# A change to a kernel

A Trainium2 kernel in raw Bass for eight cores. Each change is traced through the code before it is run; then its result is given, and at the end why.

## The inputs

From the reference program:

~~~python
D_MODEL = 2048
BATCH = 1
SEQ = 512
DEPTH = 1
HEAD_DIM = 128
N_Q_HEADS = 8
N_KV_HEADS = 2
GQA_GROUP = N_Q_HEADS // N_KV_HEADS
ATTN_WIDTH = N_Q_HEADS * HEAD_DIM
KV_WIDTH = N_KV_HEADS * HEAD_DIM
WINDOW = 128
BLOCK = 128
N_BUCKETS = 32
MAX_DISTANCE = 128
HY_WIDTH = D_MODEL - ATTN_WIDTH
HY_ORDER = 2
SHORT_CONV = 3
POS_BANDS = 16
POS_EMB = 1 + 2 * POS_BANDS
FILTER_HIDDEN = 64
FAST_DECAY_PCT = 0.3
SLOW_DECAY_PCT = 1.5
DECAY_TARGET = 1e-2
MIX_WIDTH = ATTN_WIDTH + HY_WIDTH
IN_COLS = ATTN_WIDTH + 2 * KV_WIDTH + (HY_ORDER + 1) * HY_WIDTH
NORM_GROUP = 128
N_KEYS = 128
N_EXPERTS = N_KEYS * N_KEYS
PEER_HEADS = 8
PEER_QDIM = 256
PEER_QHALF = PEER_QDIM // 2
PEER_TOPK = 16
PEER_CHUNK = 128
NEG = -1e30
kernel_name = "hymba_swa_hyena_peer_deepnorm"
_drawn_inputs = setup_inputs
def setup_inputs(seed: int = 0) -> dict:
    key = jax.random.key(seed)
    ks = iter(jax.random.split(key, 40))
    beta = (8.0 * DEPTH) ** (-0.25)
    def nrm(shape, scale):
        return jax.random.normal(next(ks), shape, jnp.float32) * scale
    L = DEPTH
    return {
        "x": nrm((BATCH, SEQ, D_MODEL), 1.0),
        "ln0_g": 1.0 + nrm((D_MODEL,), 0.02),
        "ln0_b": nrm((D_MODEL,), 0.02),
        "rel_bias": nrm((N_BUCKETS, N_Q_HEADS), 0.5),
        "w_in": nrm((L, D_MODEL, IN_COLS), D_MODEL ** -0.5),
        "sink": nrm((L, N_Q_HEADS), 0.5),
        "conv_w": nrm((L, SHORT_CONV, (HY_ORDER + 1) * HY_WIDTH), 0.6),
        "conv_b": nrm((L, (HY_ORDER + 1) * HY_WIDTH), 0.02),
        "f_w1": nrm((L, POS_EMB, FILTER_HIDDEN), POS_EMB ** -0.5),
        "f_b1": nrm((L, FILTER_HIDDEN), 0.1),
        "f_freq1": 1.0 + nrm((L, FILTER_HIDDEN), 0.1),
        "f_w2": nrm((L, FILTER_HIDDEN, FILTER_HIDDEN), FILTER_HIDDEN ** -0.5),
        "f_b2": nrm((L, FILTER_HIDDEN), 0.1),
        "f_freq2": 1.0 + nrm((L, FILTER_HIDDEN), 0.1),
        "f_w3": nrm((L, FILTER_HIDDEN, HY_ORDER * 2 * HY_WIDTH), FILTER_HIDDEN ** -0.5),
        "hy_bias": nrm((L, HY_ORDER, HY_WIDTH), 0.1),
        "mix_norm_g": 1.0 + nrm((L, MIX_WIDTH), 0.02),
        "w_out": nrm((L, MIX_WIDTH, D_MODEL), beta * MIX_WIDTH ** -0.5),
        "ln1_g": 1.0 + nrm((L, D_MODEL), 0.02),
        "ln1_b": nrm((L, D_MODEL), 0.02),
        "peer_wq": nrm((L, D_MODEL, PEER_HEADS * PEER_QDIM), D_MODEL ** -0.5),
        "peer_subkeys": nrm((L, 2, N_KEYS, PEER_QHALF), PEER_QHALF ** -0.5),
        "peer_u": nrm((L, N_EXPERTS, D_MODEL), D_MODEL ** -0.5),
        "peer_v": nrm((L, N_EXPERTS, D_MODEL), beta),
        "ln2_g": 1.0 + nrm((L, D_MODEL), 0.02),
        "ln2_b": nrm((L, D_MODEL), 0.02),
    }
def setup_inputs(seed=0):
    import zlib
    import numpy as np
    out = dict(_drawn_inputs(seed))
    spreads = {}
    factors = {'sink': 64.0, 'ln2_g': 8.071, 'ln2_b': 7.757}
    for name, (base, spread) in spreads.items():
        noise = np.random.default_rng([zlib.crc32(name.encode()), seed]).standard_normal(out[name].shape)
        drawn = base * np.exp(spread * noise) if base else spread * noise
        out[name] = __import__('jax').numpy.asarray(drawn.astype(out[name].dtype))
    for name, factor in factors.items():
        out[name] = (out[name] * factor).astype(out[name].dtype)
    return out
~~~

## The kernel

This version passes the check below. Parts that the changes do not touch are left out, as marked.

~~~python
import math
from contextlib import ExitStack
import numpy as np
import concourse.bass as bass
from concourse import mybir
F32 = mybir.dt.float32
F32R = mybir.dt.float32r
U32 = mybir.dt.uint32
ALU = mybir.AluOpType
ACT = mybir.ActivationFunctionType
AX_X = mybir.AxisListType.X
CORES = 8
P = 128
D = 2048
T = 512
KC = D // P
TT = T // P
OWN = T // CORES
OWN_AT = 128
WIN = 320
NQ, NKV = 8, 2
PAIRS_Q = NQ // 2
HY = 1024
HC = HY // P
# ... lines 25 to 27 left out
NFILT = 64
PH, TOPK, NKEYS = 8, 16, 128
PICKS = PH // 2 * TOPK
HALF = 1024
WB = 2 * HALF
RAW = 4
# ... lines 34 to 41 left out
UNIT = 256
UNITS = 2 * HY // UNIT
KB = 1024
class Scope(ExitStack):
    def __init__(self, nc, at, prefix="", last=False):
        super().__init__()
        self.prefix, self.last = prefix, last
        self.nc, self.at, self.base = nc, int(at), -(-nc.sbuf_base // 64) * 64
    def sb(self, name, shape, dt=F32):
        tile = self.nc.alloc_sbuf_tensor_at(self.prefix + name, shape, dt, offset=self.base + self.at)
        self.at += -(-4 * math.prod(shape[1:]) // 64) * 64
        assert self.base + self.at <= self.nc.sbuf_usable_end, name
        return tile
    def ps(self, name, shape):
        return self.enter_context(self.nc.psum_tensor(self.prefix + name, shape, F32))
    def sem(self, name):
        sem = self.enter_context(self.nc.semaphore(self.prefix + name))
        if not self.last:
            self.callback(self.nc.sync.sem_clear, sem)
        return sem
class Chain:
    def __init__(self, engine, sem):
        self.engine, self.sem, self.links = engine, sem, 0
    def mark(self, ins):
        self.links += 1
        ins.then_inc(self.sem, 1)
        return self.links
    def link(self, ins):
        self.engine.wait_ge(self.sem, self.mark(ins))
def load_first_pieces(sp, raw, raw_landed, weights):
    for i in range(RAW):
        sp.dma_start(raw[:, i, :], weights[i // 2, :, i % 2, :]).then_inc(raw_landed[i], 16)
class WeightSplit:
    def __init__(self, s, name, raw, raw_landed, weights, split, n_blocks):
        self.raw, self.raw_landed, self.weights, self.split, self.n = raw, raw_landed, weights, split, n_blocks
        self.places = split.shape[1]
        self.hi_ready = s.sem(f"{name}_hi_ready")
        self.lo_ready = [s.sem(f"{name}_lo_ready{i}") for i in range(2)]
# ... lines 80 to 82 left out
    def part(self, i, which):
        return self.block(i // 2)[:, which, (i % 2) * HALF:(i % 2 + 1) * HALF]
    def load(self, sp, first, end):
        for i in range(first, end):
            sp.wait_ge(self.lo_ready[i % 2], (i - RAW) // 2 + 1)
            sp.dma_start(self.raw[:, i % RAW, :], self.weights[i // 2, :, i % 2, :]
                         ).then_inc(self.raw_landed[i % RAW], 16)
    def high(self, act, n):
# ... lines 91 to 94 left out
        for i in (2 * n, 2 * n + 1):
            act.wait_ge(self.raw_landed[i % RAW], 16 * (i // RAW + 1))
            act.activation(self.part(i, 0), self.raw[:, i % RAW, :], ACT.Copy).then_inc(self.hi_ready, 1)
    def low(self, engine, i):
        if i < 2 * self.n:
            engine.wait_ge(self.hi_ready, i + 1)
            engine.tensor_tensor(self.part(i, 1), self.raw[:, i % RAW, :], self.part(i, 0).bitcast(F32), ALU.subtract
                                 ).then_inc(self.lo_ready[i % 2], 1)
    def wait_block(self, pe, n):
        for half in range(2):
            pe.wait_ge(self.lo_ready[half], n + 1)
class GroupNorm:
    def __init__(self, s, small, name, groups, ready):
# ... lines 108 to 111 left out
        self.eps = small.sb(f"{name}_eps", [P, 1])
        self.eps_set = s.sem(f"{name}_eps_set")
        self.mixed = s.sem(f"{name}_mixed")
        self.squared = s.sem(f"{name}_squared")
        self.summed = s.sem(f"{name}_summed")
        self.rooted = s.sem(f"{name}_rms_ready")
    def set_eps(self, dve):
        dve.memset(self.eps[:, :], 1e-6).then_inc(self.eps_set, 1)
    def square(self, act, mix, i):
        act.wait_ge(self.mixed, i + 1)
        if i >= 1:
            act.wait_ge(self.summed, i)
        act.activation(self.squares[:, :], mix.rearrange("p k t -> p (k t)"), ACT.Square).then_inc(self.squared, 1)
    def sums(self, pe, out, ones, i):
        pe.wait_ge(self.squared, i + 1)
        pe.matmul(out, ones[:, :], self.squares[:, :], start=True, stop=True).then_inc(self.summed, 1)
    def root(self, act, sums, i):
        act.wait_ge(self.summed, i + 1)
        if i == 0:
            act.wait_ge(self.eps_set, 1)
        else:
            act.wait_ge(self.ready, i)
        act.activation(self.rms[:, :], sums, ACT.Sqrt, bias=self.eps[:, :], scale=1.0 / P).then_inc(self.rooted, 1)
    def normalise(self, dve, link, mix, i):
        dve.wait_ge(self.rooted, i + 1)
        link(dve.reciprocal(self.rms[:, :], self.rms[:, :]))
        link(dve.tensor_tensor(mix, mix, self.rms[:, :].rearrange("p (k t) -> p k t", t=OWN), ALU.mult))
class RowNorm:
    def __init__(self, s, small, name, rows):
        self.rows = rows
        self.stats = small.sb(f"{name}_stats", [P, 4, 6])
        self.mv = small.sb(f"{name}_meanvar", [P, 2])
        self.std = small.sb(f"{name}_std", [P, 1])
        self.rstd = small.sb(f"{name}_rstd", [P, 1])
        self.shift = small.sb(f"{name}_shift", [P, 1])
        self.eps = small.sb(f"{name}_eps", [P, 1])
        self.eps_set = s.sem(f"{name}_eps_set")
        self.var_ready = s.sem(f"{name}_var_ready")
        self.std_ready = s.sem(f"{name}_std_ready")
        self.ready = s.sem(f"{name}_scale_ready")
    def set_eps(self, dve):
        dve.memset(self.eps[:, :], 1e-5).then_inc(self.eps_set, 1)
    def quarter(self, dve, q, values):
        return dve.bn_stats(self.stats[0:self.rows, q, :], values)
    def variance(self, dve):
        n = self.rows
        dve.bn_aggr(self.mv[0:n, :], self.stats[0:n, :, :]).then_inc(self.var_ready, 1)
    def root(self, act):
        n = self.rows
        act.wait_ge(self.eps_set, 1)
        act.wait_ge(self.var_ready, 1)
        act.activation(self.std[0:n, :], self.mv[0:n, 1:2], ACT.Sqrt, bias=self.eps[0:n, :]).then_inc(self.std_ready, 1)
    def scale(self, dve, link):
        n = self.rows
        dve.wait_ge(self.std_ready, 1)
        link(dve.reciprocal(self.rstd[0:n, :], self.std[0:n, :]))
        dve.tensor_scalar(self.shift[0:n, :], self.mv[0:n, 0:1], self.rstd[0:n, :], -1.0, ALU.mult, ALU.mult
                          ).then_inc(self.ready, 1)
def keep_clock(pe, bank, ones, n):
# ... lines 171 to 197 stand in the diff
        X0 = early.sb("h0", [P, TT, D])
        n_pos = a["posT"].shape[0]
        rb = pre.sb("rel_bias_sb", [32, NQ])
        onehot = pre.sb("bucket_onehot_sb", [32, 512])
        mask = pre.sb("band_mask_sb", [NQ, 512])
        rows = pre.sb("bias_rows_sb", [NQ, 512])
        z = pre.sb("posT_sb", [n_pos, T])
        w1s = pre.sb("w1_sb", [n_pos, NFILT])
        w2s = pre.sb("w2_sb", [NFILT, P])
        cols = pre.sb("filter_cols", [P, 4])
# ... lines 208 to 231 stand in the diff
        turn_ps = s.ps("norm0_turned", [P, 512])
        misc_ps = s.ps("opening_acc", [P, 512])
        x_landed = [s.sem(f"x_landed{t}") for t in range(TT)]
# ... lines 235 to 251 stand in the diff
        rows_sb = s.sem("bias_rows_masked")
        rows_out = s.sem("bias_rows_stored")
        own_stored = s.sem("own_rows_stored")
# ... lines 255 to 260 stand in the diff
        hi_ready = s.sem("norm0_hi_ready")
# ... lines 262 to 273 stand in the diff
        block = s.enter_context(nc.Block())
        TASKS = opening_tasks()
        N_NET = 4
        MISC_BIAS, MISC_NORM = 3, 4
        def unit(u):
            return u % 2, u // 2 * UNIT
        def tokens(t):
            return slice(t // 2 + 2 * P * (t % 2), 2 * P * (t % 2 + 1), 2)
        @block.sync
        def _(sp):
            sp.dma_start(z[:, :], a["posT"]).then_inc(landed, 16)
            sp.dma_start(w1s[:, :], a["f_w1"]).then_inc(landed, 16)
            sp.dma_start(w2s[:, :], a["f_w2"]).then_inc(landed, 16)
            sp.dma_start(cols[:, :], a["filter_cols"]).then_inc(landed, 16)
            def load_x(t):
                sp.dma_start(X0[:, t, :], a["x"][t * P:(t + 1) * P, :]).then_inc(x_landed[t], 16)
# ... lines 290 to 299 stand in the diff
            sp.dma_start(ln_cols[:, :, :], a["ln0_cols"]).then_inc(ln_landed, 16)
            sp.dma_start(rb[:, :], a["rel_bias"]).then_inc(tables, 16)
# ... lines 302 to 324 stand in the diff
                    m = 2 * u + j
                    if m == 2 * UNITS - 1:
# ... lines 327 to 340 stand in the diff
        @block.tensor
        def _(pe):
            pe.wait_ge(landed, 16 * N_NET)
            for task, i in TASKS:
                if task == "hidden":
                    if i == 0:
                        pe.matmul(misc_ps[0:NFILT, :], w1s[:, :], z[:, :], start=True, stop=True).then_inc(misc_ready, 1)
                    else:
                        pe.wait_ge(sines, 1)
                        pe.matmul(misc_ps[:, :], w2s[:, :], hidden[0:NFILT, :], start=True, stop=True
                                  ).then_inc(misc_ready, 1)
                elif task == "bias":
                    pe.wait_ge(tables, 48)
                    pe.wait_ge(sines, 2)
                    pe.matmul(misc_ps[0:NQ, :], rb[:, :], onehot[:, :], start=True, stop=True).then_inc(misc_ready, 1)
                elif task == "taps":
                    u, t = i // TT, i % TT
                    if i == 0:
                        pe.wait_ge(hidden_split, 1)
                    if t == 0:
                        pe.wait_ge(w3_split, u + 1)
                    if i >= 2:
                        pe.wait_ge(decayed, i - 1)
                    out = taps_ps[:, i % 2, :]
                    pe.matmul(out, hidden_parts[:, tokens(t)], w3_hi[:, u % 2, :, :].rearrange("p d c -> p (d c)"),
                              start=True, stop=False)
                    pe.matmul(out, hidden_parts[0:NFILT, tokens(t)], w3_lo[:, u % 2, :, :].rearrange("p d c -> p (d c)"),
                              start=False, stop=True).then_inc(h_ready, 1)
                elif task == "norms":
                    if i == 0:
                        pe.wait_ge(rows_sb, 1)
# ... lines 372 to 392 stand in the diff
                        pe.wait_ge(norm_kept, u + 1)
                    part = 1 if task == "imag" else 0
                    at = part * 2 * P + j * P
                    for par in range(2):
                        for x in range(2):
                            mm = pe.matmul(piece_ps[:, i % 2, par, part * UNIT:(part + 1) * UNIT],
                                           dft[:, 2 * par + x, at:at + P], sums[:, u % 2, part, 2 * par + x, :],
                                           start=x == 0, stop=x == 1)
                    if task == "real":
                        mm.then_inc(pieces, 1)
                elif task == "turn":
                    t, q = i // 4, i % 4
                    pe.wait_ge(normed, i + 1)
                    if i >= 1:
                        pe.wait_ge(y_ready, i)
                    for k in range(4):
                        col = (4 * q + k) * P
                        mm = pe.transpose(turn_ps[:, k * P:(k + 1) * P], X0[:, t, col:col + P], consts["ident"][:, :])
                    mm.then_inc(turned, 1)
            keep_clock(pe, taps_ps[:, 0, :], consts["ones"], 12)
        @block.vector
        def _(dve):
            links = Chain(dve, chain)
            def sine_argument(i):
                dve.wait_ge(misc_ready, i + 1)
                n = NFILT * (i + 1)
                x, turn = arg[0:n, :], turns[0:n, :]
                links.link(dve.tensor_scalar(x, misc_ps[0:n, :], cols[0:n, 2 * i:2 * i + 1],
                                             cols[0:n, 2 * i + 1:2 * i + 2], ALU.add, ALU.mult))
                links.link(dve.tensor_scalar(turn, x, 0.5 / math.pi, ROUND_MAGIC, ALU.mult, ALU.add))
                links.link(dve.tensor_scalar(turn, turn, ROUND_MAGIC, None, ALU.subtract))
# ... lines 424 to 435 stand in the diff
                if task == "hidden":
                    sine_argument(i)
                elif task == "hidden_parts":
# ... lines 439 to 449 stand in the diff
                elif task == "stats":
                    t, q = i // 4, i % 4
                    if q == 0:
                        dve.wait_ge(x_landed[t], 16)
                    ins = dve.bn_stats(stats[:, t, q, :], X0[:, t, q * 512:(q + 1) * 512])
# ... lines 455 to 496 stand in the diff
                        dve.wait_ge(g_stored[i % 2], 16 * (i // 2))
# ... lines 498 to 531 stand in the diff
            for task, i in TASKS:
                if task == "hidden":
                    act.wait_ge(reduced, i + 1)
                    n = NFILT * (i + 1)
                    act.activation(hidden[0:n, :], arg[0:n, :], ACT.Sin).then_inc(sines, 1)
# ... lines 537 to 569 stand in the diff
                        act.wait_ge(combined, i)
                    act.activation(even[:, :, :], piece_ps[:, i % 2, 0, :].rearrange("p (a c) -> p a c", a=2),
                                   ACT.Copy).then_inc(even_kept, 1)
                elif task == "split":
                    act.wait_ge(decayed, TT * UNITS)
                    w.high(act, i)
                elif task == "turn":
# ... lines 577 to 580 left out
                    if i >= 2:
                        act.wait_ge(lo_ready, i - 1)
                    for k in range(4):
                        c = 4 * q + k
                        ins = act.activation(y_norm[:, i % 2, k, :], turn_ps[:, k * P:(k + 1) * P], ACT.Identity,
                                             scale=ln_cols[:, 0, c:c + 1], bias=ln_cols[:, 1, c:c + 1])
                    ins.then_inc(y_ready, 1)
                    act.wait_ge(y_ready, i + 1)
                    act.activation(xs[:, 0, 4 * q:4 * q + 4, t * P:(t + 1) * P], y_norm[:, i % 2, :, :], ACT.Copy
                                   ).then_inc(hi_ready, 1)
# ... lines 591 to 601 left out
def projection_tasks():
    after = {("hy", 0): [("values", 0), ("queries", 0)], ("hy", 1): [("scores", 0)], ("hy", 4): [("queries", 1)],
             ("hy", 10): [("x2_side", 0), ("attn_squares", 0)], ("hy", 11): [("attn_norm", 0)],
             ("hy", 13): [("x2_side", 1)]}
# ... lines 606 to 610 left out
    tasks = []
# ... lines 612 to 617 left out
def projection_stage(nc, at, w, xs, own, mixT, consts, bias, bias_landed, a, v_tok, x1_tok, x2,
                     rcol, gain, g_stored, hidden_at, bias_at, halves_at, attn_halves, conv_ahead):
    with Scope(nc, at) as s, Scope(nc, hidden_at) as dead, Scope(nc, bias_at) as after_bias, \
# ... lines 621 to 637 left out
        taps = s.sb("taps", [P, 3 * HC, 3])
# ... lines 639 to 821 left out
        def _(dve):
            links = Chain(dve, chain)
            def prepare():
# ... lines 825 to 827 left out
                norms = rcol[:, :, :].rearrange("p o c -> p (o c)")
# ... lines 829 to 918 left out
        def _(act):
# ... lines 920 to 922 left out
            for task, i in TASKS:
                if task == "block":
# ... lines 925 to 928 left out
                    elif kind == "hy":
                        if n >= RING:
                            act.wait_ge(conv_turned, n - RING + 1)
                        act.activation(conv[:, n % RING, :], acc[:, big_index(kind, n) % BANKS, :], ACT.Identity,
                                       scale=taps[:, n, 1:2], bias=tap_bias[:, n:n + 1]).then_inc(centre, 1)
# ... lines 934 to 987 left out
class LongConvs:
# ... lines 989 to 1032 left out
    def piece(self, pe, m):
# ... lines 1034 to 1039 left out
        for q in range(4):
            par, part = q // 2, q % 2
# ... lines 1042 to 1084 left out
    def combine(self, engine, m):
# ... lines 1086 to 1097 left out
class Mixing:
# ... lines 1099 to 1102 left out
        self.attn_halves, self.consts, self.gain = attn_halves, consts, gain
# ... lines 1104 to 1131 left out
    def sums(self, c):
# ... lines 1133 to 1135 left out
    def turn(self, pe, c):
# ... lines 1137 to 1178 left out
class SecondNorm:
    def __init__(self, s, small, mixing, acc, h1, hT, hT_split, h0_own, g0, b0, gain, bias, consts):
        self.mixing, self.acc, self.h1, self.hT, self.hT_split, self.consts = mixing, acc, h1, hT, hT_split, consts
        self.cols = small.sb("norm1_cols", [P, 2, KC])
        self.h0_own, self.g0, self.b0, self.gain, self.bias = h0_own, g0, b0, gain, bias
# ... lines 1184 to 1187 left out
        self.added = s.sem("residual_added")
# ... lines 1189 to 1194 left out
        self.hi_ready = s.sem("h1_turned_hi_ready")
        self.lo_ready = s.sem("h1_turned_lo_ready")
# ... lines 1197 to 1208 left out
    def residual(self, engine, half):
        engine.wait_ge(self.h0_landed, 64)
        ready = self.h0_gained[half]
        for x in range(2):
            part = self.h0_own[:, self.at(2 * half + x)]
            engine.tensor_tensor(part, part, self.g0[:, self.at(2 * half + x)], ALU.mult).then_inc(ready, 1)
        for x in range(2):
            part = self.h0_own[:, self.at(2 * half + x)]
# ... lines 1217 to 1231 left out
    def centre(self, dve, q):
        part = self.h1[:, self.at(q)]
# ... lines 1234 to 1240 left out
    def vector_second(self, dve):
# ... lines 1242 to 1247 left out
        for q in range(5):
            if q < 4:
                part = self.h1[:, self.at(q)]
                dve.tensor_tensor(part, part, self.gain[:, self.at(q)], ALU.mult).then_inc(self.gained, 1)
            if q >= 1:
                part = self.h1[:, self.at(q - 1)]
# ... lines 1254 to 1256 left out
    def scalar(self, act):
        self.norm.root(act)
        act.wait_ge(self.cols_landed, 16)
        for q in range(4):
            ks = slice(4 * q, 4 * q + 4)
            act.wait_ge(self.turned, q + 1)
            for x in range(4):
                k = 4 * q + x
                last = act.activation(self.hT[:, k, :], self.acc[:, (6 + q) % 8, x * OWN:(x + 1) * OWN], ACT.Identity,
                                      scale=self.cols[:, 0, k:k + 1], bias=self.cols[:, 1, k:k + 1])
# ... lines 1267 to 1269 left out
    def turn(self, pe):
# ... lines 1271 to 1280 left out
class Routing:
# ... lines 1282 to 1284 left out
        self.acc, self.mixing, self.second, self.consts = acc, mixing, second, consts
# ... lines 1286 to 1389 left out
    def exponentials(self, act, g):
        act.wait_ge(self.topped, g + 1)
        act.activation(self.gates[:, g * TOPK:(g + 1) * TOPK], self.top[:, g, :], ACT.Exp,
                       bias=self.minus_max[:, g:g + 1], accum_out=self.total[:, g:g + 1]).then_inc(self.exps, 1)
# ... lines 1394 to 1448 left out
class Experts:
    LAST = 2 * PICKS
    ONE_SUM = LAST - 3
    AFTER_WQ = 5
    def __init__(self, s, late, small, ring, acc, h1, routing, consts):
        self.ring, self.acc, self.h1, self.routing, self.consts = ring, acc, h1, routing, consts
# ... lines 1455 to 1457 left out
        self.bias = late.sb("norm2_bias", [OWN, D])
        self.dots = small.sb("expert_dots", [P, PICKS])
        self.weights = small.sb("expert_weights", [P, PICKS])
# ... lines 1461 to 1495 left out
        at = slice(g * TOPK, (g + 1) * TOPK)
        act.wait_ge(self.used, (g + 1) * TOPK)
        act.activation(self.weights[:, at], self.dots[:, at], ACT.Gelu).then_inc(self.gelued, 1)
    def accumulate(self, dve, link):
# ... lines 1500 to 1502 left out
        for n in range(PICKS, self.LAST):
# ... lines 1504 to 1509 left out
            for at in [slice(0, D)] if n < self.LAST - 1 else [slice(q * 512, (q + 1) * 512) for q in range(4)]:
                sums = self.out[:, 1 if n >= self.ONE_SUM else n % 2, at]
# ... lines 1512 to 1528 left out
    def vector_norm(self, dve, link):
# ... lines 1530 to 1536 left out
        for gain, add in ((0, None), (1, None), (2, None), (3, 2), (None, 3)):
            if gain is not None:
                part = self.X[:, gain * 512:(gain + 1) * 512]
# ... lines 1540 to 1545 left out
        at = slice(q * 512, (q + 1) * 512)
        engine.wait_ge(self.gained, q + 1)
        engine.tensor_tensor(self.X[:, at], self.X[:, at], self.bias[:, at], ALU.add).then_inc(self.ready[q // 2], 1)
    def scalar_norm(self, act):
        self.norm.root(act)
        act.wait_ge(self.norm.ready, 1)
        for q in range(4):
            act.activation(self.X[:, q * 512:(q + 1) * 512], self.acc[0:OWN, Mixing.OUT_BANK + q, :], ACT.Identity,
                           scale=self.norm.rstd[0:OWN, :], bias=self.norm.shift[0:OWN, :]).then_inc(self.centred, 1)
# ... lines 1555 to 1576 left out
        late.at = at["work"] + 8 * KB
# ... lines 1578 to 1726 left out
def build(nc, a):
    at = {}
    with Scope(nc, 0) as s:
        consts = {name: s.sb(f"{name}_sb", [P, P]) for name in ("ident", "ones", "fold")}
        at["hidden"] = s.at
        hidden = s.sb("filter_hidden", [P, T])
# ... lines 1733 to 1739 left out
        bias = s.sb("attention_bias", [P, PAIRS_Q, WIN])
# ... lines 1741 to 1746 left out
        xs = s.sb("h0T_split", [P, 2, KC, T], F32R)
        at["raw"] = s.at
        raw = s.sb("raw_weights", [P, RAW, HALF])
# ... lines 1750 to 1759 left out
    with Scope(nc, at["mixT"]) as s:
        y_norm = s.sb("norm0_y", [P, 2, 4, P])
    with Scope(nc, at["x2"]) as s:
        hidden_parts = s.sb("hidden_parts", [P, T], F32R)
# ... lines 1764 to 1772 left out
    with Scope(nc, 0, last=True) as whole:
# ... lines 1774 to 1776 left out
        with Scope(nc, 0, "filters_") as outer:
            g_stored = [outer.sem(f"spectra_stored{i}") for i in range(2)]
            bias_landed = outer.sem("bias_landed")
# ... lines 1780 to 1864 left out
    a["bias_rows"] = nc.dram_tensor("bias_rows", (NQ, OWN, 512), F32).ap()
# ... lines 1866 to 1878 left out
~~~

## The check

Each version is built for the chip and then run in the instruction-level simulator with its race detector on. The run must end, and the outputs must be finite and agree with the reference within bounds. A version can fail by a data race, a semaphore race, a deadlock, NaN or inf, wrong values, a read of memory that it has not written, or a refusal by the build. The simulator fills memory that was never written with NaN and refuses most reads of bytes that still belong to an earlier tile. The race detector takes semaphore waits and drains, with what follows from them, as order. Queue order serves between TensorE's matmuls and transposes, except in the row-tile case below; on another engine it does not order a compute instruction's write after an earlier compute instruction's read, whatever the distance. It also counts as data races, when nothing orders them, two engines on one PSUM bank and 32-partition quadrant, reads included; two matmuls from different row tiles of one tiling mode into one bank and quadrant; and two Pool instructions in which different Q7 cores both read or both write the same 16 partitions, the cores being counted from each operand's start partition. A wait on an engine's compute instruction covers its earlier compute instructions. Most reads of SBUF or PSUM bytes last written under another tensor's name are refused, padding included.

## Change 1, to the kernel above

~~~diff
--- before.py
+++ after.py
@@ -171,27 +171,38 @@
     for _ in range(n):
         pe.matmul(bank[:, 0:P], ones[:, :], ones[:, :], start=True, stop=True)
 def opening_tasks():
+    turns = [(0, 1), (2, 3), (4, 5, 6), (7, 8), (9, 10, 11), (12, 13), (14, 15), ()]
     def stats(t):
-        return [[("stats", 4 * t + q)] if t < TT else [] for q in range(4)]
-    tasks = [("hidden", 0)] + sum(stats(0), []) + [("w3_high", 0), ("w3_high", 1), ("hidden", 1), ("w3", 0), ("w3", 1),
-                                                   ("hidden_parts", 0)]
-    tasks += [("taps", m) for m in range(TT)]
-    tasks += [("bias", 0), ("apply", 0), ("apply", 1)]
-    for u in range(UNITS - 1):
-        taps = [[("taps", TT * (u + 1) + t)] for t in range(TT)]
-        if u % 2 == 1:
-            taps = [tap + stat for tap, stat in zip(taps, stats((u + 1) // 2))]
+        return [("stats", 4 * t + q) for q in range(4)]
+    tasks = [("hidden", 0)] + stats(0) + [("w3", 0), ("w3", 1), ("hidden", 1), ("hidden_parts", 0)]
+    tasks += [("taps", m) for m in range(TT)] + [("abs", 0), ("abs", 1)]
+    tasks += [("bias", 0), ("scale", 0)] + [("apply", i) for i in turns[0]]
+    for u in range(UNITS):
+        taps = [[("taps", TT * (u + 1) + t)] if u + 1 < UNITS else [] for t in range(TT)]
+        if u in (0, 2, 4):
+            taps = [tap + [stat] for tap, stat in zip(taps, stats(u // 2 + 1))]
+        turn = [[("turn", i)] for i in turns[u]] + 3 * [[]]
         tasks += taps[0]
         if u >= 1:
             tasks.append(("combine", 2 * u - 1))
-        tasks += [("imag", 2 * u), ("turn", 2 * u)] + taps[1] + [("norms", u)]
+        if u == UNITS - 1:
+            tasks.append(("split", 0))
+        tasks += [("imag", 2 * u)] + turn[0] + taps[1] + [("norms", u)]
         if u + 2 < UNITS:
-            tasks += [("w3_high", u + 2), ("w3", u + 2)]
-        tasks += [("imag", 2 * u + 1)] + taps[2] + taps[3] + [("real", 2 * u), ("combine", 2 * u)]
-        tasks += [("turn", 2 * u + 1), ("real", 2 * u + 1), ("apply", 2 * u + 2), ("apply", 2 * u + 3)]
-    u = UNITS - 1
-    tasks += [("combine", 2 * u - 1), ("split", 0), ("imag", 2 * u), ("turn", 2 * u), ("norms", u), ("split", 1)]
-    tasks += [("imag", 2 * u + 1), ("turn", 2 * u + 1), ("real", 2 * u), ("combine", 2 * u), ("real", 2 * u + 1)]
+            tasks.append(("w3", u + 2))
+        if u == UNITS - 1:
+            tasks.append(("split", 1))
+        tasks += [("imag", 2 * u + 1)] + turn[2] + taps[2] + taps[3]
+        if u + 1 < UNITS:
+            tasks.append(("abs", 2 * u + 2))
+        tasks += [("real", 2 * u), ("combine", 2 * u)]
+        if u + 1 < UNITS:
+            tasks.append(("abs", 2 * u + 3))
+        if u in (0, 2, 4):
+            tasks.append(("scale", u // 2 + 1))
+        tasks += turn[1] + [("real", 2 * u + 1)]
+        if u + 1 < UNITS:
+            tasks += [("apply", i) for i in turns[u + 1]]
     return tasks + [("combine", 2 * UNITS - 1)]
 def opening_stage(nc, early_at, prelude_at, w_at, a, xs, y_norm, consts, hidden, hidden_parts, bias, bias_landed, rcol, g_stored, w):
     with Scope(nc, early_at) as early, Scope(nc, prelude_at) as pre, Scope(nc, w_at) as s:
@@ -208,24 +219,26 @@
         arg = pre.sb("sin_arg", [P, T])
         turns = pre.sb("sin_turns", [P, T])
         decay = s.sb("decay", [P, 2, TT, UNIT])
-        w3 = s.sb("w3", [P, 2, 2, HY])
+        w3 = s.sb("w3_pairs", [P, 2, 2, 2, UNIT])
+        w3_mix = s.sb("w3_sum_difference", [P, 2, 2, UNIT])
         w3_hi = s.sb("w3_hi", [P, 2, 2, UNIT], F32R)
         w3_lo = s.sb("w3_lo", [NFILT, 2, 2, UNIT], F32R)
+        hy_bias_rows = [s.sb("hy_bias_row0", [1, HY])]
         dft = s.sb("filter_dft", [P, TT, T])
-        taps = s.sb("taps", [P, 2, 2, UNIT])
-        abs_taps = s.sb("abs_taps", [P, 2, 2, UNIT])
+        abs_taps = s.sb("abs_taps", [P, 2, TT, UNIT])
         s.at = w_at + 4 * 2 * SLOTS * WB
         G = s.sb("spectrum_piece", [P, 2, 2, 2, UNIT])
         sums = s.sb("taps_sum_difference", [P, 2, 2, TT, UNIT])
-        abs_sum = s.sb("abs_sum", [P, 2, 2, UNIT])
+        hy_bias_rows.append(s.sb("hy_bias_row1", [1, HY]))
         even = s.sb("even_part", [P, 2, UNIT])
-        bias_row = s.sb("hy_bias_row", [1, UNIT])
         norm_row = s.sb("norm_row", [1, UNIT])
+        lag0_row = s.sb("lag0_row", [1, UNIT])
         ln_cols = s.sb("norm0_cols", [P, 2, KC])
         stats = s.sb("norm0_stats", [P, TT, 4, 6])
         mv = s.sb("norm0_meanvar", [P, TT, 2])
         std = s.sb("norm0_std", [P, TT])
         rstd = s.sb("norm0_rstd", [P, TT])
+        shift = s.sb("norm0_shift", [P, TT])
         eps = s.sb("norm0_eps", [P, 1])
         taps_ps = s.ps("taps_acc", [P, 2, 512])
         piece_ps = s.ps("filter_spectrum_acc", [P, 2, 2, 512])
@@ -235,17 +248,17 @@
         landed = s.sem("filter_net_landed")
         tables = s.sem("bias_tables_landed")
         constants_landed = s.sem("constants_landed")
-        w3_landed = s.sem("w3_landed")
+        w3_landed = [s.sem(f"w3_landed{p}") for p in range(UNITS // 2)]
+        w3_mixed = s.sem("w3_sum_difference_ready")
         decay_landed = [s.sem(f"decay_landed{i}") for i in range(HY // UNIT)]
         dft_landed = s.sem("filter_dft_landed")
         ln_landed = s.sem("norm0_cols_landed")
-        row_landed = s.sem("hy_bias_row_landed")
+        rows_landed = s.sem("hy_bias_rows_landed")
         hidden_hi = s.sem("hidden_hi_ready")
         hidden_split = s.sem("hidden_split_ready")
         w3_hi_ready = s.sem("w3_hi_ready")
         w3_split = s.sem("w3_split_ready")
         chain = s.sem("opening_chain")
-        pool_chain = s.sem("opening_pool_chain")
         misc_ready = s.sem("misc_bank_ready")
         reduced = s.sem("sin_arg_ready")
         sines = s.sem("sines_ready")
@@ -255,6 +268,7 @@
         eps_set = s.sem("norm0_eps_set")
         var_ready = s.sem("norm0_var_ready")
         std_ready = s.sem("norm0_std_ready")
+        scaled = s.sem("norm0_scale_ready")
         normed = s.sem("norm0_rows_ready")
         turned = s.sem("norm0_bank_turned")
         y_ready = s.sem("norm0_gained")
@@ -262,12 +276,12 @@
         lo_ready = s.sem("norm0_lo_ready")
         h_ready = s.sem("taps_ready")
         decayed = s.sem("taps_decayed")
+        abs_begun = s.sem("abs_begun")
         abs_ready = s.sem("abs_ready")
+        abs_paired = s.sem("abs_pairs_added")
         abs_added = s.sem("abs_added")
-        summed = s.sem("taps_summed")
         norm_ready = s.sem("filter_norm_ready")
         norm_kept = s.sem("filter_norm_kept")
-        row_used = s.sem("hy_bias_row_used")
         pieces = s.sem("spectrum_pieces_ready")
         even_kept = s.sem("even_part_kept")
         combined = s.sem("spectrum_combined")
@@ -290,10 +304,13 @@
             def load_decay(i):
                 sp.dma_start(decay[:, i % 2, :, :], a["decay"][:, :, i * UNIT:(i + 1) * UNIT]
                              ).then_inc(decay_landed[i], 16)
+            def load_w3(p):
+                pairs = a["f_w3"].rearrange("f (o d c) -> f o d c", o=2, d=2)
+                for half in range(2):
+                    sp.dma_start(w3[half * NFILT:(half + 1) * NFILT, p % 2, :, :, :],
+                                 pairs[:, :, :, p * UNIT:(p + 1) * UNIT]).then_inc(w3_landed[p], 16)
             load_x(0)
-            for half in range(2):
-                sp.dma_start(w3[half * NFILT:(half + 1) * NFILT, :, :, :],
-                             a["f_w3"].rearrange("f (o d c) -> f o d c", o=2, d=2)).then_inc(w3_landed, 16)
+            load_w3(0)
             load_decay(0)
             for name in ("ident", "ones", "fold"):
                 sp.dma_start(consts[name][:, :], a[name]).then_inc(constants_landed, 16)
@@ -302,23 +319,23 @@
             sp.dma_start(onehot[:, :], a["bucket_onehot"]).then_inc(tables, 16)
             sp.dma_start(mask[:, :], a["band_mask"]).then_inc(tables, 16)
             sp.dma_start(dft[:, :, :], a["filter_dft"]).then_inc(dft_landed, 16)
+            load_x(1)
+            for o in range(2):
+                sp.dma_start(hy_bias_rows[o][:, :], a["hy_bias"][o:o + 1, :]).then_inc(rows_landed, 16)
+            load_w3(1)
             load_decay(1)
-            for t in range(1, TT):
+            for t in range(2, TT):
                 load_x(t)
-            def load_bias_row(u):
-                o, c = unit(u)
-                sp.dma_start(bias_row[:, :], a["hy_bias"][o:o + 1, c:c + UNIT]).then_inc(row_landed, 16)
-            load_bias_row(0)
             sp.wait_ge(rows_sb, 1)
             bias_rows = a["bias_rows"]
             sp.dma_start(bias_rows, rows[:, :].unsqueeze(1).to_broadcast([NQ, OWN, 512])).then_inc(rows_out, 16)
-            sp.wait_ge(rows_out, 16)
-            for e in range(2):
-                rows_at = bass.AP(bias_rows.tensor, 255 - OWN_AT + e * OWN * 512,
-                                  [[511, OWN], [2 * OWN * 512, PAIRS_Q], [1, WIN]])
-                sp.dma_start(bias[e * OWN:(e + 1) * OWN, :, :], rows_at).then_inc(bias_landed, 16)
-            sp.wait_ge(sines, 2)
-            load_first_pieces(sp, w.raw, w.raw_landed, w.weights)
+            def load_bias():
+                sp.wait_ge(rows_out, 16)
+                for e in range(2):
+                    rows_at = bass.AP(bias_rows.tensor, 255 - OWN_AT + e * OWN * 512,
+                                      [[511, OWN], [2 * OWN * 512, PAIRS_Q], [1, WIN]])
+                    sp.dma_start(bias[e * OWN:(e + 1) * OWN, :, :], rows_at).then_inc(bias_landed, 16)
+                load_first_pieces(sp, w.raw, w.raw_landed, w.weights)
             for u in range(UNITS):
                 o, c = unit(u)
                 for j in range(2):
@@ -327,14 +344,15 @@
                         w.load(sp, RAW, 2 * RAW)
                     sp.wait_ge(combined, m + 1)
                     sp.dma_start(a["spectra"][o, 2 * (c // UNIT) + j], G[:, m % 2, :, :, :]).then_inc(g_stored[m % 2], 16)
-                    if j == 0 and u + 1 < UNITS:
-                        sp.wait_ge(row_used, u + 1)
-                        load_bias_row(u + 1)
                 if u in (0, 2):
                     i = u // 2 + 2
+                    sp.wait_ge(w3_mixed, 2 * i - 2)
+                    load_w3(i)
                     sp.wait_ge(decayed, TT * (2 * i - 2))
                     load_decay(i)
-                if u == UNITS // 2 - 1:
+                if u == 3:
+                    load_bias()
+                if u == UNITS // 2:
                     sp.wait_ge(normed, 4 * (OWN_AT // P + 1))
                     sp.dma_start(a["h0_dram"], X0[0:OWN, OWN_AT // P, :]).then_inc(own_stored, 16)
             sp.wait_ge(own_stored, 16)
@@ -372,21 +390,19 @@
                         pe.wait_ge(constants_landed, 48)
                     else:
                         pe.wait_ge(norm_kept, i)
-                    pe.wait_ge(abs_added, (TT - 1) * (i + 1))
-                    for d in range(2):
-                        pe.matmul(misc_ps[:, 0:UNIT], consts["ones"][:, :], abs_sum[:, i % 2, d, :], start=d == 0,
-                                  stop=d == 1)
+                    pe.wait_ge(abs_added, i + 1)
+                    abs_sum = abs_taps[:, i % 2, 0, :]
+                    pe.matmul(misc_ps[:, 0:UNIT], consts["ones"][:, :], abs_sum, start=True, stop=True)
                     for x in range(UNIT // P):
-                        for d in range(2):
-                            mm = pe.matmul(misc_ps[:, UNIT + x:UNIT + x + 1], abs_sum[:, i % 2, d, x * P:(x + 1) * P],
-                                           consts["ones"][:, 0:1], start=d == 0, stop=d == 1)
+                        mm = pe.matmul(misc_ps[:, UNIT + x:UNIT + x + 1], abs_sum[:, x * P:(x + 1) * P],
+                                       consts["ones"][:, 0:1], start=True, stop=True)
                     mm.then_inc(norm_ready, 1)
                 elif task in ("imag", "real"):
                     u, j = i // 2, i % 2
                     if task == "imag":
                         if i == 0:
                             pe.wait_ge(dft_landed, 16)
-                        pe.wait_ge(summed, TT * (u + 1))
+                        pe.wait_ge(decayed, TT * (u + 1))
                         if i >= 2:
                             pe.wait_ge(combined, i - 1)
                     else:
@@ -424,12 +440,6 @@
                 links.link(dve.scalar_tensor_tensor(x, turn, -TWO_PI_HI, x, ALU.mult, ALU.add))
                 links.link(dve.scalar_tensor_tensor(x, turn, -TWO_PI_LO, x, ALU.mult, ALU.add))
                 dve.tensor_scalar(x, x, PI_BELOW, -PI_BELOW, ALU.min, ALU.max).then_inc(reduced, 1)
-            def low_part(n):
-                t, q = n // 4, n % 4
-                dve.wait_ge(hi_ready, n + 1)
-                at = (slice(None), slice(4 * q, 4 * q + 4), slice(t * P, (t + 1) * P))
-                dve.tensor_tensor(xs[:, 1][at], y_norm[:, n % 2, :, :], xs[:, 0][at].bitcast(F32), ALU.subtract
-                                  ).then_inc(lo_ready, 1)
             dve.memset(eps[:, :], 1e-5).then_inc(eps_set, 1)
             dve.wait_ge(landed, 16 * N_NET)
             for task, i in TASKS:
@@ -439,11 +449,6 @@
                     dve.wait_ge(hidden_hi, 1)
                     low = hidden_parts[NFILT:P, :]
                     dve.tensor_tensor(low, hidden[NFILT:P, :], low.bitcast(F32), ALU.subtract).then_inc(hidden_split, 1)
-                elif task == "w3":
-                    o, c = unit(i)
-                    dve.wait_ge(w3_hi_ready, i + 1)
-                    dve.tensor_tensor(w3_lo[:, i % 2, :, :], w3[0:NFILT, o, :, c:c + UNIT],
-                                      w3_hi[0:NFILT, i % 2, :, :].bitcast(F32), ALU.subtract).then_inc(w3_split, 1)
                 elif task == "bias":
                     dve.wait_ge(misc_ready, MISC_BIAS)
                     dve.tensor_tensor(rows[:, :], misc_ps[0:NQ, :], mask[:, :], ALU.add).then_inc(rows_sb, 1)
@@ -455,42 +460,42 @@
                     if q == 3:
                         links.link(ins)
                         dve.bn_aggr(mv[:, t, :], stats[:, t, :, :]).then_inc(var_ready, 1)
-                elif task == "apply":
-                    t, q = i // 4, i % 4
-                    if q == 0:
-                        dve.wait_ge(std_ready, t + 1)
-                        links.link(dve.reciprocal(rstd[:, t:t + 1], std[:, t:t + 1]))
-                    part = X0[:, t, q * 512:(q + 1) * 512]
-                    dve.tensor_scalar(part, part, mv[:, t, 0:1], rstd[:, t:t + 1], ALU.subtract, ALU.mult
-                                      ).then_inc(normed, 1)
+                elif task == "scale":
+                    dve.wait_ge(std_ready, i + 1)
+                    links.link(dve.reciprocal(rstd[:, i:i + 1], std[:, i:i + 1]))
+                    dve.tensor_scalar(shift[:, i:i + 1], mv[:, i, 0:1], rstd[:, i:i + 1], -1.0, ALU.mult, ALU.mult
+                                      ).then_inc(scaled, 1)
                 elif task == "taps":
                     u, t = i // TT, i % TT
                     if t == 0:
                         dve.wait_ge(decay_landed[u // 2], 16)
+                        if u >= 2:
+                            dve.wait_ge(pieces, 2 * (u - 1))
                     dve.wait_ge(h_ready, i + 1)
-                    if i >= 2:
-                        dve.wait_ge(summed, i - 1)
-                        dve.wait_ge(abs_ready, i - 1)
-                    dve.tensor_tensor(taps[:, i % 2, :, :], taps_ps[:, i % 2, :].rearrange("p (d c) -> p d c", d=2),
+                    dve.tensor_tensor(sums[:, u % 2, :, t, :], taps_ps[:, i % 2, :].rearrange("p (d c) -> p d c", d=2),
                                       decay[:, u // 2 % 2, t, :].unsqueeze(1).to_broadcast([P, 2, UNIT]), ALU.mult
                                       ).then_inc(decayed, 1)
-                    if i == 2:
-                        dve.wait_ge(abs_ready, TT * u + 2)
-                        added = abs_sum[:, u % 2, :, :]
-                        dve.tensor_tensor(added, added, abs_taps[:, 1, :, :], ALU.add).then_inc(abs_added, 1)
+                elif task == "abs":
+                    u, h = i // 2, i % 2
+                    dve.wait_ge(abs_begun, i + 1)
+                    size = abs_taps[:, u % 2, 2 * h:2 * h + 2, :]
+                    difference = sums[:, u % 2, 1, 2 * h:2 * h + 2, :]
+                    links.link(dve.tensor_tensor(size, size, difference, ALU.max))
+                    dve.scalar_tensor_tensor(size, difference, -1.0, size, ALU.mult, ALU.max).then_inc(abs_ready, 1)
                 elif task == "norms":
                     o, c = unit(i)
+                    lag0 = sums[0:1, i % 2, 0, 0, :]
+                    dve.tensor_tensor(lag0_row[:, :], lag0, sums[0:1, i % 2, 1, 0, :], ALU.add)
                     dve.wait_ge(norm_ready, i + 1)
-                    dve.wait_ge(row_landed, 16 * (i + 1))
+                    if i == 0:
+                        dve.wait_ge(rows_landed, 32)
                     norms = rcol[:, o, c // P:(c + UNIT) // P]
                     dve.tensor_scalar(norms, misc_ps[:, UNIT:UNIT + UNIT // P], 1e-6, None, ALU.add)
-                    links.link(dve.tensor_scalar(norm_row[:, :], misc_ps[0:1, 0:UNIT], 1e-6, None, ALU.add))
+                    links.link(dve.scalar_tensor_tensor(norm_row[:, :], misc_ps[0:1, 0:UNIT], 1e-6,
+                                                        hy_bias_rows[o][:, c:c + UNIT], ALU.add, ALU.mult))
+                    dve.scalar_tensor_tensor(lag0, lag0_row[:, :], 0.5, norm_row[:, :], ALU.mult, ALU.add
+                                             ).then_inc(norm_kept, 1)
                     dve.reciprocal(norms, norms)
-                    links.link(dve.tensor_tensor(norm_row[:, :], norm_row[:, :], bias_row[:, :], ALU.mult))
-                    dve.sem_inc(row_used, 1)
-                    dve.wait_ge(summed, TT * i + 1)
-                    lag0 = sums[0:1, i % 2, 0, 0, :]
-                    dve.tensor_tensor(lag0, lag0, norm_row[:, :], ALU.add).then_inc(norm_kept, 1)
                 elif task == "combine":
                     dve.wait_ge(even_kept, i + 1)
                     if i >= 2:
@@ -498,34 +503,41 @@
                     odd = piece_ps[:, i % 2, 1, :].rearrange("p (a c) -> p a c", a=2)
                     dve.tensor_tensor(G[:, i % 2, :, 0, :], even[:, :, :], odd, ALU.add)
                     dve.tensor_tensor(G[:, i % 2, :, 1, :], even[:, :, :], odd, ALU.subtract).then_inc(combined, 1)
-                elif task == "turn":
-                    if i >= 1:
-                        low_part(i - 1)
                 elif task == "split":
                     w.low(dve, 2 * i + 1)
-            low_part(4 * TT - 1)
         @block.gpsimd
         def _(pool):
-            links = Chain(pool, pool_chain)
+            def low_part(n):
+                t, q = n // 4, n % 4
+                pool.wait_ge(hi_ready, n + 1)
+                at = (slice(None), slice(4 * q, 4 * q + 4), slice(t * P, (t + 1) * P))
+                pool.tensor_tensor(xs[:, 1][at], y_norm[:, n % 2, :, :], xs[:, 0][at].bitcast(F32), ALU.subtract
+                                   ).then_inc(lo_ready, 1)
             for task, i in TASKS:
-                if task == "taps":
-                    u, t = i // TT, i % TT
-                    if t == 0 and u >= 2:
-                        pool.wait_ge(pieces, 2 * (u - 1))
-                    forward, backward = taps[:, i % 2, 0, :], taps[:, i % 2, 1, :]
-                    pool.wait_ge(decayed, i + 1)
-                    if t == 0:
-                        pool.wait_ge(abs_ready, i + 1)
-                        links.link(pool.memset(taps[0:1, i % 2, 1, :], 0.0))
-                    pool.tensor_tensor(sums[:, u % 2, 0, t, :], forward, backward, ALU.add)
-                    pool.tensor_tensor(sums[:, u % 2, 1, t, :], forward, backward, ALU.subtract).then_inc(summed, 1)
-                    for add in {1: (1,) if u >= 1 else (), 3: (2, 3)}.get(t, ()):
-                        added = abs_sum[:, u % 2, :, :]
-                        pool.wait_ge(abs_ready, TT * u + add + 1)
-                        if add >= 2:
-                            pool.wait_ge(abs_added, (TT - 1) * u + add - 1)
-                        pool.tensor_tensor(added, added, abs_taps[:, add % 2, :, :], ALU.add).then_inc(abs_added, 1)
+                if task == "w3":
+                    if i % 2 == 0:
+                        pool.wait_ge(w3_landed[i // 2], 32)
+                    forward, backward = (w3[:, i // 2 % 2, i % 2, d, :] for d in range(2))
+                    pool.tensor_tensor(w3_mix[:, i % 2, 0, :], forward, backward, ALU.add)
+                    pool.tensor_tensor(w3_mix[:, i % 2, 1, :], forward, backward, ALU.subtract).then_inc(w3_mixed, 1)
+                    pool.wait_ge(w3_hi_ready, i + 1)
+                    if i >= 2:
+                        pool.wait_ge(h_ready, TT * (i - 1))
+                    pool.tensor_tensor(w3_lo[:, i % 2, :, :], w3_mix[0:NFILT, i % 2, :, :],
+                                       w3_hi[0:NFILT, i % 2, :, :].bitcast(F32), ALU.subtract).then_inc(w3_split, 1)
+                elif task == "abs" and i % 2 == 1:
+                    u = i // 2
+                    pairs = abs_taps[:, u % 2, 0:2, :]
+                    pool.wait_ge(abs_ready, 2 * u + 2)
+                    pool.tensor_tensor(pairs, pairs, abs_taps[:, u % 2, 2:4, :], ALU.add).then_inc(abs_paired, 1)
+                    pool.wait_ge(abs_paired, u + 1)
+                    pool.tensor_tensor(abs_taps[:, u % 2, 0, :], abs_taps[:, u % 2, 0, :], abs_taps[:, u % 2, 1, :], ALU.add
+                                       ).then_inc(abs_added, 1)
+                elif task == "turn" and i >= 1:
+                    low_part(i - 1)
                 elif task == "split":
+                    if i == 0:
+                        low_part(4 * TT - 1)
                     w.low(pool, 2 * i)
         @block.scalar
         def _(act):
@@ -537,33 +549,30 @@
                 elif task == "hidden_parts":
                     act.wait_ge(sines, 2)
                     act.activation(hidden_parts[:, :], hidden[:, :], ACT.Copy).then_inc(hidden_hi, 1)
-                elif task == "w3_high":
-                    o, c = unit(i)
-                    if i == 0:
-                        act.wait_ge(w3_landed, 32)
+                elif task == "w3":
+                    act.wait_ge(w3_mixed, i + 1)
                     if i >= 2:
                         act.wait_ge(h_ready, TT * (i - 1))
                         act.wait_ge(w3_split, i - 1)
-                    act.activation(w3_hi[:, i % 2, :, :], w3[:, o, :, c:c + UNIT], ACT.Copy).then_inc(w3_hi_ready, 1)
-                elif task == "stats" and i % 4 == 3:
-                    t = i // 4
-                    if t == 0:
-                        act.wait_ge(eps_set, 1)
-                    act.wait_ge(var_ready, t + 1)
-                    act.activation(std[:, t:t + 1], mv[:, t, 1:2], ACT.Sqrt, bias=eps[:, :]).then_inc(std_ready, 1)
-                elif task == "taps":
+                    act.activation(w3_hi[:, i % 2, :, :], w3_mix[:, i % 2, :, :], ACT.Copy).then_inc(w3_hi_ready, 1)
+                elif task == "taps" and i % 2 == 1:
                     u, t = i // TT, i % TT
                     act.wait_ge(decayed, i + 1)
-                    if t == 0:
-                        if u >= 2:
-                            act.wait_ge(norm_ready, u - 1)
-                        out = abs_sum[:, u % 2, :, :]
-                    else:
-                        added = (TT - 1) * u + (1 if t == 3 else 0)
-                        if added >= 1:
-                            act.wait_ge(abs_added, added)
-                        out = abs_taps[:, t % 2, :, :]
-                    act.activation(out, taps[:, i % 2, :, :], ACT.Abs).then_inc(abs_ready, 1)
+                    if t == 1 and u >= 2:
+                        act.wait_ge(norm_ready, u - 1)
+                    act.activation(abs_taps[:, u % 2, t - 1:t + 1, :], sums[:, u % 2, 0, t - 1:t + 1, :], ACT.Abs
+                                   ).then_inc(abs_begun, 1)
+                elif task == "scale":
+                    if i == 0:
+                        act.wait_ge(eps_set, 1)
+                    act.wait_ge(var_ready, i + 1)
+                    act.activation(std[:, i:i + 1], mv[:, i, 1:2], ACT.Sqrt, bias=eps[:, :]).then_inc(std_ready, 1)
+                elif task == "apply":
+                    t, q = i // 4, i % 4
+                    act.wait_ge(scaled, t + 1)
+                    part = X0[:, t, q * 512:(q + 1) * 512]
+                    act.activation(part, part, ACT.Identity, scale=rstd[:, t:t + 1], bias=shift[:, t:t + 1]
+                                   ).then_inc(normed, 1)
                 elif task == "combine":
                     act.wait_ge(pieces, i + 1)
                     if i >= 1:
~~~

### Trace

1. Hunks in diff order.
 - `opening_tasks`: new `turns` table. `w3_high` is folded into `w3`. New tasks `abs` and `scale`; `turn`, `apply` and `stats` are placed anew.
 - Allocations: `w3` becomes pairs (8 KiB), plus `w3_mix`, two `hy_bias_rows`, `abs_taps` of 8 KiB, `lag0_row` and `shift`. `taps`, `abs_sum` and `bias_row` go.
 - Semaphores: `w3_landed[p]`, `w3_mixed`, `rows_landed`, `scaled`, `abs_begun`, `abs_paired` are new. `summed`, `row_used`, `pool_chain`, `row_landed` go.
 - SP: `load_w3` per pair, row loads once, `load_bias` and the raw pieces after u = 3, own store after u = 4.
 - PE: norms read `abs_taps[:, i % 2, 0, :]`; imag waits on `decayed`.
 - DVE: taps write `sums` directly. `abs`, `scale` and a new norms body appear; `low_part` leaves.
 - Pool: `w3` mixing and low part, pair sums, `low_part`.
 - ACT: `w3`, Abs on odd taps, `scale`, `apply`.

2. Space. Below the fixed `s.at`, the old sizes were decay 8, w3 16, w3_hi 4, w3_lo 4, dft 8, taps 4, abs_taps 4 = 48 KiB. The new ones are 8 + 8 + 4 + 4 + 4 + 4 + 8 + 8 = 48 KiB. Above it, `abs_sum` (4 KiB) gives way to row 1 (4 KiB), and `bias_row` to `lag0_row`. Only `shift`, 64 bytes, is added.

3. Does the `w3` pipeline order its buffers? `load_w3(2)` refills slot 0 after `w3_mixed` >= 2, which covers units 0 and 1. `load_w3(3)` refills slot 1 after 4. Pool rewrites `w3_mix[:, 0]` at i = 2; ACT's read of i = 0 ended at `w3_hi_ready` 1, already waited on. Pool's own read of i = 0 is an earlier read on the same engine, which queue order does not cover. Pool's `pool.wait_ge(abs_paired, u + 1)` in task `abs` 1 follows that read and waits on a later Pool instruction. `w3_lo` at i = 2 waits `h_ready` >= 4, unit 0's four taps.

4. The sum and difference math: `abs_taps` starts as |f+b|, then takes max with f-b and with -(f-b), giving |f|+|b|. ACT increments `abs_begun` twice per unit, and DVE `abs` i waits i + 1, so the counts match. `sums` for u = 2 waits `pieces` >= 2, the two real pieces of unit 0. Lag 0: 0.5·((f+b)+(f-b)) = f, plus norm times bias. PE reads part 0 in real only after `norm_kept`, and imag reads part 1 alone. In norms, the link on `norm_row` also covers the unlinked writes of `lag0_row` and `norms`.

5. Scale and apply. `shift` = -mean·rstd, and ACT forms rstd·x + shift. Scale 1 stands in u = 0, after stats 4 to 7; apply 4 to 6 end u = 1. For t = 2, stats 8 to 11 and scale 2 lie in u = 2, before apply 8. `act.wait_ge(scaled, t + 1)` orders ACT's reads of `rstd` and `shift`.

6. The order of the turns. The list is `turn = [[("turn", i)] for i in turns[u]] + 3 * [[]]`, and it is spent as `turn[0]` after imag 2u, then `turn[2]` after imag 2u+1, then `turn[1]` before real 2u+1.
 - u = 0: (0, 1) gives turn 0, nothing, turn 1.
 - u = 1: (2, 3) gives turn 2, nothing, turn 3.
 - u = 2: (4, 5, 6) gives turn 4, then turn 6, then turn 5.
 Does any consumer depend on rising i?

7. PE at turn 6. It waits `normed` >= 7; ACT has applied 0 to 6 by the end of u = 1, so that passes. Then `pe.wait_ge(y_ready, i)` asks for `y_ready` >= 6. Each ACT turn adds one: turns 0, 1, 2, 3, 4 give 5. A sixth can come only from ACT's next turn task, which is also turn 6.

8. ACT at turn 6. Its first waits are left out, but the printed `if i >= 2: act.wait_ge(lo_ready, i - 1)` asks for `lo_ready` >= 5. Pool runs `low_part(i - 1)` at turns 1 to 4, giving n = 0 to 3 and `lo_ready` = 4. Pool at turn 6 runs `low_part(5)`, whose `pool.wait_ge(hi_ready, n + 1)` asks for 6 while `hi_ready` is 5 after ACT's turn 4. So ACT waits on Pool and Pool on ACT, and PE waits on ACT. Even with that removed, ACT's increment would bring `y_ready` to 6 while `act.wait_ge(y_ready, i + 1)` asks for 7.

9. Could another instruction free one of the three? `y_ready` and `hi_ready` are incremented only in ACT's turn, `lo_ready` only in `low_part`. Turn 5 lies behind turn 6 in the list that PE, DVE, Pool and ACT walk. DVE then stops at taps 14: the PE matmul for it stands after turn 6, so `h_ready` stays at 14. Nothing closes the question; the queues stand still.

10. Does a race come before that point? SP's removed `sines` wait guarded `raw`, if it lies over the prelude tiles. `load_bias` now follows `combined` >= 8, which follows DVE's bias step and ACT's sines, so the order holds (and SP never reaches it here). The hy_bias row 0, under weight block 1 if slots are 16 KiB each, is last read in norms 6. That precedes DVE's last taps, and the split waits for `decayed` 32. Turn 0 reads `ident` before PE's wait on `constants_landed`; the transfers before it are issued ahead of `dft`, whose semaphore PE has waited on. The Trainium skill's DMA page says that completion is not FIFO per issuing engine, so this spot is left open here. Yet its place among PE's waits is unaltered by the change.

11. The three-turn entries at u = 2 and again at u = 4 (9, 11, 10) break the counting semaphores, which assume rising i. The stop at turn 6 occurs on every schedule, from printed waits alone. The `ident` read is only a possible matter. The forecast is a deadlock among PE, ACT and Pool in unit 2.

Verdict before the run: it deadlocks (chance of passing: 3 in 100).

### Result

The version deadlocked.

~~~text
DeadlockException: Deadlock detected!
simulate(): machine quiescent with 5 timeline(s) still parked — deadlock:
  Core 0: PE waits for ACT, ACT waits for PE.
  Core 0: PE is stuck at I-339 (EventSemaphore, just before kernel.py:426): norm0_gained (Sem153) is 5 and must be >= 6. ACT I-1186 (Activation, kernel.py:594) would add 1, but comes 5 instructions after I-1181, where ACT is stuck; 10 more instructions would add to it.
  Core 0: ACT is stuck at I-1181 (EventSemaphore, just before kernel.py:594): norm0_bank_turned (Sem152) is 5 and must be >= 7. PE I-343 (Matmult, kernel.py:426) would add 1, but comes 4 instructions after I-339, where PE is stuck; 10 more instructions would add to it.
  Core 0: SP is stuck at I-137 (EventSemaphore, just before kernel.py:346): spectrum_combined (Sem166) is 4 and must be >= 5. DVE I-785 (TensorTensor, kernel.py:505) would add 1, but comes 15 instructions after I-770, where DVE is stuck; 11 more instructions would add to it.
  Core 0: DVE is stuck at I-770 (EventSemaphore, just before kernel.py:475): taps_ready (Sem156) is 14 and must be >= 15. PE I-346 (Matmult, kernel.py:385) would add 1, but comes 7 instructions after I-339, where PE is stuck; 17 more instructions would add to it.
  Core 0: PL is stuck at I-1008 (EventSemaphore, just before kernel.py:514): norm0_hi_ready (Sem154) is 5 and must be >= 6. ACT I-1188 (Activation, kernel.py:598) would add 1, but comes 7 instructions after I-1181, where ACT is stuck; 10 more instructions would add to it.
~~~

## Trying a fix

Steps 6 to 9 found it: turn 6 precedes turn 5, so norm0_gained is 5 against 6, norm0_bank_turned 5 against 7 and norm0_hi_ready 5 against 6. A repair must place the turns in rising order; exchanging the list positions also mends 9, 11, 10 and keeps apply's order.

~~~diff
--- before.py
+++ after.py
@@ -193,5 +193,5 @@
         if u == UNITS - 1:
             tasks.append(("split", 1))
-        tasks += [("imag", 2 * u + 1)] + turn[2] + taps[2] + taps[3]
+        tasks += [("imag", 2 * u + 1)] + turn[1] + taps[2] + taps[3]
         if u + 1 < UNITS:
             tasks.append(("abs", 2 * u + 2))
@@ -201,5 +201,5 @@
         if u in (0, 2, 4):
             tasks.append(("scale", u // 2 + 1))
-        tasks += turn[1] + [("real", 2 * u + 1)]
+        tasks += turn[2] + [("real", 2 * u + 1)]
         if u + 1 < UNITS:
             tasks += [("apply", i) for i in turns[u + 1]]
~~~

Turns 0 to 15 now rise, so every count on normed, turned, y_ready, hi_ready and lo_ready has its producer earlier in the list. In rows of two the second turn moves ahead of taps 2 and 3; its apply already ended the unit before. No space changes. The left-out lines and the ident read in turn 0, left open above, may still hide a second fault, but the printed reuse of buffers appears ordered. Chance of passing: 82 in 100.

The patched version passed the check.

The run confirms that rising turns end the deadlock, and within the check it bears out the forecast's word on buffer reuse; the patched version was not run on a chip. The patch cures the fault. It gives up the place of the second turn in two-turn rows. Padding such a row in the middle, where `turn` is built, would keep it. The forecast's "its apply already ended the unit before" is false for unit 0: `("apply", 1)` stands ahead of the loop. Its "has its producer earlier in the list" does not hold for `turned`: PE raises that count in the same turn task in which ACT waits for it, and PE's part of the task does not need ACT's part.

## Why change 1 failed

Turn i waits on counting semaphores for a number that includes the turns before it, so the list must emit turns in rising i. The rule comes from the waits and increments in the code. Before the change each unit emitted turn 2u and then turn 2u + 1 at two fixed places, so no row could run out of order. A chip would hang too: the cycle consists of semaphore waits no instruction can satisfy. Not run on a chip.

The trace in hindsight. The forecast of a deadlock was right. Steps 6 and 7 decided it: the emitted order of unit 2 and PE's wait at turn 6.

Step 8 is false in "So ACT waits on Pool and Pool on ACT": ACT is parked earlier, on `norm0_bank_turned`, and has not reached `lo_ready`. The reported cycle is PE and ACT, so step 11's "among PE, ACT and Pool" is false too; Pool only waits for ACT. ACT's reported wait stands in left-out lines; step 8 noted that its first waits are left out.

Step 9's `h_ready` 14 and step 8's `hi_ready` 5 match the message. Step 10's open point on `ident` exists unchanged in the patched version, which the checker accepted; that says nothing of a chip.

To carry over. When a task list is rewritten so that items are handed out by index into fixed slots, write out the emitted order for each length of entry, here up to three turns, and compare it with every wait on a counting semaphore whose count is computed from the item's number.
